# A change to a kernel

A Trainium2 kernel in Tile. Each change is traced through the code before it is run; then its result is given, and at the end why.

## The inputs

From the reference program:

~~~python
D_MODEL = 1024
BATCH = 1
SEQ = 256
DEPTH = 1
D_SSM = 512
SSM_GROUP = 16
N_SSM_GROUPS = D_SSM // SSM_GROUP
SSM_STATE = 64
N_ATT_HEADS = 8
ATT_HEAD_DIM = 64
D_ATT = N_ATT_HEADS * ATT_HEAD_DIM
D_MIX = D_SSM + D_ATT
D_IN_PROJ = D_SSM + 3 * D_ATT
MOBA_BLOCK = 256
MOBA_TOPK = 3
Q_CHUNK = 32
PEER_HEADS = 8
PEER_KEY_DIM = 256
PEER_HALF = PEER_KEY_DIM // 2
PEER_N_KEYS = 128
PEER_N_EXPERTS = PEER_N_KEYS * PEER_N_KEYS
PEER_TOPK = 16
TOKEN_CHUNK = 128
LN_EPS = 1e-5
DN_ALPHA = (2.0 * DEPTH) ** 0.25
DN_BETA = (8.0 * DEPTH) ** -0.25
NEG = -1e30
kernel_name = "hymba_s5_moba_peer_deepnorm"
~~~

The reference program's inputs, by name, type and shape:

~~~text
x: float32 [1, 256, 1024]
w_in: float32 [1, 1024, 2048]
ssm_a_re: float32 [1, 32, 64]
ssm_a_im: float32 [1, 32, 64]
ssm_log_dt: float32 [1, 32]
ssm_b_re: float32 [1, 32, 64, 16]
ssm_b_im: float32 [1, 32, 64, 16]
ssm_c_re: float32 [1, 32, 16, 64]
ssm_c_im: float32 [1, 32, 16, 64]
ssm_d: float32 [1, 32, 16]
ssm_w_glu: float32 [1, 512, 512]
w_out: float32 [1, 1024, 1024]
ln1_g: float32 [1, 1024]
ln1_b: float32 [1, 1024]
peer_w_q: float32 [1, 1024, 2048]
peer_sub_keys: float32 [1, 8, 2, 128, 128]
peer_u: float32 [1, 16384, 1024]
peer_v: float32 [1, 16384, 1024]
ln2_g: float32 [1, 1024]
ln2_b: float32 [1, 1024]
~~~

## The kernel

This version passes the check below. Parts that the changes do not touch are left out, as marked.

~~~python
import math
from contextlib import ExitStack
from itertools import chain
import concourse.bass as bass
import concourse.tile as tile
from concourse import mybir
F32 = mybir.dt.float32
F32R = mybir.dt.float32r
BF = mybir.dt.bfloat16
F16 = mybir.dt.float16
I32 = mybir.dt.int32
U32 = mybir.dt.uint32
AF = mybir.ActivationFunctionType
OP = mybir.AluOpType
AX = mybir.AxisListType
PSUM = bass.MemoryType.PSUM
D = 1024
T = 256
ND = D // 128
NPAIR = 16
NCH = 64
NK = 128
NHEAD = 8
TOPK = 16
LN_EPS = 1e-5
ALPHA = 2.0 ** 0.25
LOG2E = 1.0 / math.log(2.0)
LN2_HI = 0.693359375
LN2_LO = math.log(2.0) - LN2_HI
SC = (0.5 ** (1.0 / 3.0) * 3.0 / 8.0) ** 0.2
GSC = 2.0 ** 14
MAGIC = 1.5 * 2.0 ** 23
PI2_1 = 6.28125
PI2_2 = math.floor((2.0 * math.pi - PI2_1) * 2.0 ** 20) / 2.0 ** 20
PI2_3 = 2.0 * math.pi - PI2_1 - PI2_2
NEGBIG = -1e30
def f32(ap):
    return ap.bitcast(F32)
CFG = dict(order='mask prm zero u par b q min e1 k e0 rt c0 c kin rot s0 v a0 s1 a0 o0 a1 a1 a1 a1 a0 a0 a1 a0 o1 glu',
           u='VVVP',
           q='PPPV',
           k='VPVV',
           v='PPPV',
           glu='VV',
           wo='VPPPVVVV',
           post='VV',
           yt='AAAAVVVVVVVPVVVV',
           sst=0,
           late=[7],
           cp='PP')
def layer(ctx, tc, I, out, tap=None, upto=None):
    nc = tc.nc
    V, S, P, PE = nc.vector, nc.scalar, nc.gpsimd, nc.tensor
    const = ctx.enter_context(tc.tile_pool(name="const", bufs=1))
    stream = ctx.enter_context(tc.tile_pool(name="stream", bufs=1))
    RAWB, HIB, LOB = 4, 3, 3
    def load(src):
        raw = stream.tile([128, 1024], F32, tag="raw", bufs=RAWB, name="raw")
        nc.sync.dma_start(raw, src.rearrange("p a b -> p (a b)") if len(src.shape) == 3 else src)
        return raw
    def split(raw, eng=V, hi=None, lo=None):
        if hi is None:
            hi = stream.tile([128, 1024], F32R, tag="hi", bufs=HIB, name="hi")
            lo = stream.tile([128, 1024], F32R, tag="lo", bufs=LOB, name="lo")
        S.copy(hi, raw)
        eng.tensor_tensor(lo, raw, f32(hi), op=OP.subtract)
        return hi, lo
    ident = const.tile([128, 128], F32, name="ident")
    iotal = const.tile([128, TOPK, TOPK], BF, name="iotal")
    i1T = const.tile([128, T], F16, name="i1T")
    i2T = const.tile([128, T], F16, name="i2T")
    gT = const.tile([128, 2, T], F16, name="gT")
    GT = 8
    iotaq = const.tile([128, 128, 2], F16, name="iotaq")
    dram = ctx.enter_context(tc.tile_pool(name="dram", bufs=1, space=bass.MemoryType.DRAM))
    res_d = dram.tile([2, 128, D], F32, name="res_d")
    with tc.tile_pool(name="ip", bufs=1) as ip:
        di = ip.tile([128, 128], I32, name="di")
        P.iota(di, pattern=[[1, 128]], base=0, channel_multiplier=-1)
        V.tensor_scalar(ident, di, 0.0, None, op0=OP.is_equal)
        P.iota(iotaq, pattern=[[1, 128], [0, 2]], base=0, channel_multiplier=0,
               allow_small_or_imprecise_dtypes=True)
        P.iota(iotal, pattern=[[1, TOPK], [0, TOPK]], base=0, channel_multiplier=0,
               allow_small_or_imprecise_dtypes=True)
    ps = ctx.enter_context(tc.tile_pool(name="ps", bufs=1, space=PSUM))
    def pbank(shape):
        return ps.tile(shape, F32, tag="w", bufs=4, name="pw")
    def sbank(shape):
        return ps.tile(shape, F32, tag="s", bufs=2, name="psb")
    def abank(shape):
        return ps.tile(shape, F32, tag="a", bufs=2, name="pa")
    with ExitStack() as px:
        keep = px.enter_context(tc.tile_pool(name="keep", bufs=1))
        mixh = keep.tile([128, 8, T], F32R, name="mixh")
        mixl = keep.tile([128, 8, T], F32R, name="mixl")
        def wload(src, eng=V):
            return split(load(src), eng)
        with ExitStack() as mx:
            sb = mx.enter_context(tc.tile_pool(name="sb", bufs=1))
            def eng(g, i):
                return P if CFG[g][i] == "P" else V
            prm = sb.tile([128, 1088], F32, name="prm")
            xTh = const.tile([128, ND, T], F32R, tag="xh", name="xTh")
            xTl = const.tile([128, ND, T], F32R, tag="xl", name="xTl")
            def w_in(blk, q):
                return I["w_in"][blk, :, 2 * q:2 * q + 2, :]
            def halves_of(raw, src):
                src = src.rearrange("p a b -> p (a b)")
                for h in range(2):
                    c = slice(512 * h, 512 * h + 512)
                    yield nc.sync.dma_start(raw[:, c], src[:, c])
            raws = [stream.tile([128, 1024], F32, tag="raw", bufs=RAWB, name="raw") for _ in range(2)]
            for _ in zip(halves_of(raws[0], I["xT"][:, 0:4, :]), halves_of(raws[1], w_in(0, 0))):
                pass
            x2 = load(I["xT"][:, 4:8, :])
            w0 = [stream.tile([128, 1024], F32R, tag=t, bufs=n, name=t)
                  for t, n in (("hi", HIB), ("lo", LOB))]
            xv = [x.rearrange("p a t -> p (a t)") for x in (xTh, xTl)]
            for h in range(2):
                c = slice(512 * h, 512 * h + 512)
                split(raws[0][:, c], V, xv[0][:, c], xv[1][:, c])
                split(raws[1][:, c], eng("u", 0), w0[0][:, c], w0[1][:, c])
            split(x2, V, xv[0][:, 1024:], xv[1][:, 1024:])
            ahead = {(0, 0): w0}
            U = sb.tile([128, NPAIR, 2, 32], F32, name="U")
            Uv = U.rearrange("p a b c -> p a (b c)")
            qk = sb.tile([128, 2, 4, T], F32, name="qk")
            def tokproj(blk, pt, eng):
                for q in range(4):
                    hi, lo = ahead.get((blk, q)) or wload(w_in(blk, q), eng[q])
                    for x, w in ((xTh, hi), (xTl, hi), (xTh, lo)):
                        for k in range(2):
                            for b in range(2):
                                d = 2 * q + k
                                PE.matmul(pt[b], x[:, d, 128 * b:128 * b + 128],
                                          w[:, 512 * k:512 * k + 512],
                                          start=d == 0 and x is xTh and w is hi,
                                          stop=d == 7 and w is lo)
            def chproj(blk, scale, eng):
                pt = [pbank([128, 2, T])[:, 0] for _ in range(4)]
                for q in range(4):
                    hi, lo = wload(w_in(blk, q), eng[q])
                    for x, w in ((xTh, hi), (xTl, hi), (xTh, lo)):
                        for k in range(2):
                            d = 2 * q + k
                            for m in range(4):
                                c = slice(512 * k + 128 * m, 512 * k + 128 * m + 128)
                                PE.matmul(pt[m], w[:, c], x[:, d],
                                          start=d == 0 and x is xTh and w is hi,
                                          stop=d == 7 and w is lo)
                for m in range(4):
                    S.activation(qk[:, blk - 1, m], pt[m], AF.Copy, scale=scale)
            pw = sb.tile([128, 40, NPAIR], F32, name="pw")
            pi = sb.tile([128, NPAIR], I32, name="pi")
            Lam = sb.tile([128, 2, NPAIR, 4], F32, name="Lam")
            LamB = sb.tile([128, 2, NPAIR, 3], F32, name="LamB")
            nreg = [0]
            def reg():
                nreg[0] += 1
                return pw[:, nreg[0] - 1]
            def tt(a, b, op, o=None):
                o = reg() if o is None else o
                V.tensor_tensor(o, a, b, op=op)
                return o
            def mul(a, b, o=None):
                return tt(a, b, OP.mult, o)
            def ts(a, s1, op0, s2=None, op1=None, o=None):
                o = reg() if o is None else o
                if op1 is None:
                    V.tensor_scalar(o, a, s1, None, op0=op0)
                else:
                    V.tensor_scalar(o, a, s1, s2, op0=op0, op1=op1)
                return o
            def stt(a, s, b, op0, op1, o=None):
                o = reg() if o is None else o
                V.scalar_tensor_tensor(o, a, s, b, op0=op0, op1=op1)
                return o
            t0, t1, t2 = reg(), reg(), reg()
            def exp_(x):
                x = ts(x, -87.0, OP.max, 88.0, OP.min, o=t0)
                k = ts(x, LOG2E, OP.mult, MAGIC, OP.add, o=t1)
                k = ts(k, MAGIC, OP.subtract, o=t1)
# ... lines 183 to 189 left out
                V.tensor_copy(pi, e)
                return stt(a, 1.0, f32(pi), OP.add, OP.mult)
            def sincos(th):
                n = ts(th, 1.0 / (2.0 * math.pi), OP.mult, MAGIC, OP.add, o=t1)
# ... lines 194 to 211 left out
                co = ts(co, -2.0, OP.mult, 1.0, OP.add, o=co)
                return si, co
            def cmul(ar, ai, br, bi, dst=(None, None)):
                rr = mul(ar, br, o=dst[0])
                ii = mul(ai, bi, o=t0)
                rr = tt(rr, ii, OP.subtract, o=rr)
                ri = mul(ar, bi, o=dst[1])
                ir = mul(ai, br, o=t0)
                ri = tt(ri, ir, OP.add, o=ri)
                return rr, ri
            def lam(k):
                return Lam[:, 0, :, k - 1], Lam[:, 1, :, k - 1]
            def s5_params():
                are, aim, ldt = (prm[:, 16 * n:16 * n + 16] for n in range(3))
                dt = exp_(ldt)
                rho = exp_(mul(are, dt))
# ... lines 228 to 250 left out
                w2 = cmul(co, si, co, si)
                w4 = cmul(*w2, *w2, dst=(rot[:, 0, :, 0], rot[:, 1, :, 0]))
                return (fr, fi), r4
            Bbd = sb.tile([128, 2, NPAIR, 4, 32], F32, name="Bbd")
            Cbd = sb.tile([128, 2, NPAIR, 5, 32], F32, name="Cbd")
            MinT = sb.tile([128, 2, NPAIR, 128], F32, name="MinT")
            Kin = sb.tile([128, NPAIR, 128], F32, name="Kin")
            big = [sb.tile([128, 1024], F32, name=f"big{n}") for n in range(4)]
            rot = sb.tile([128, 2, NPAIR, NCH], F32, name="rot")
            def bc(x, n):
                return x[:, :, None].to_broadcast([128, NPAIR, n])
            def powers(L, n, xr, xi, dst, k0, sg, EE, tmp):
                v = [b[:, :256 * n].rearrange("p (a k h) -> p a k h", k=n, h=16) for b in tmp]
                sh = [128, NPAIR, n, 16]
                lr, li = (L[:, i, :, :, None].to_broadcast(sh) for i in range(2))
                if sg < 0:
                    nl = sb.tile([128, NPAIR, n], F32, name="nl")
# ... lines 268 to 270 left out
                for i, (a, b) in enumerate(((xr, xi), (xi, xr))):
                    E = EE[i]
                    p, q = (v[(2 * i + k) % len(v)] for k in range(2))
                    E.tensor_tensor(p, a, nlr if i and sg < 0 else lr, op=OP.mult)
                    E.tensor_tensor(q, b, li, op=OP.mult)
                    for g in range(2):
                        sl = slice(64 * g, 64 * g + 64)
                        o = dst[sl, i, :, k0:k0 + n, 16 * g:16 * g + 16]
                        E.tensor_tensor(o, p[sl], q[sl],
                                        op=OP.add if i and sg > 0 else OP.subtract)
            bre, bim, cre, cim = (prm[:, 48 + 256 * n:304 + 256 * n].rearrange("p (a h) -> p a h", h=16)
                                  for n in range(4))
            halves = [slice(64 * g, 64 * g + 64) for g in range(2)]
            def s5_b(f):
                Bc = sb.tile([128, 2, NPAIR, 16], F32, tag="Bc", name="Bc")
# ... lines 286 to 296 left out
            def s5_min():
                for ri in range(2):
                    for a in range(4):
                        pt = sbank([128, 4, 128])
                        for i in range(4):
                            PE.transpose(pt[:, i], Bbd[:, ri, 4 * a + i].rearrange("p j g -> p (j g)"),
                                         ident)
                        if a % 2:
                            V.tensor_copy(MinT[:, ri, 4 * a:4 * a + 4], pt)
                        else:
                            S.copy(MinT[:, ri, 4 * a:4 * a + 4], pt)
            def s5_c0():
                for i in range(2):
                    for g, sl in enumerate(halves):
                        S.activation(Cbd[sl, i, :, 0, 16 * g:16 * g + 16], (cre, cim)[i][sl],
                                     AF.Copy, scale=-1.0 if i else 1.0)
            def s5_c():
                tmp = [sb.tile([128, 1024], F32, tag=t, name="cp") for t in ("yT", "dU")]
                powers(Lam, 4, cre, cim, Cbd, 1, -1.0, (eng("cp", 0), eng("cp", 1)), tmp)
            def s5_rot():
                n = 1
                while n < NCH:
                    wr, wi = rot[:, 0, :, n - 1:n], rot[:, 1, :, n - 1:n]
                    a = [b[:, :NPAIR * n].rearrange("p (a h) -> p a h", h=n) for b in big]
                    w = [x.to_broadcast([128, NPAIR, n]) for x in (wr, wi)]
                    src = [rot[:, i, :, 0:n] for i in range(2)]
                    V.tensor_tensor(a[0], src[0], w[0], op=OP.mult)
                    V.tensor_tensor(a[1], src[1], w[1], op=OP.mult)
                    V.tensor_tensor(rot[:, 0, :, n:2 * n], a[0], a[1], op=OP.subtract)
                    V.tensor_tensor(a[2], src[0], w[1], op=OP.mult)
                    V.tensor_tensor(a[3], src[1], w[0], op=OP.mult)
                    V.tensor_tensor(rot[:, 1, :, n:2 * n], a[2], a[3], op=OP.add)
                    n *= 2
            Rt = sb.tile([128, NPAIR, NCH], F32, name="Rt")
            def s5_rt(r4):
                S.copy(Rt[:, :, 1:], bc(r4, NCH - 1))
            def s5_kin():
                Dd = sb.tile([128, 2, T], F32, tag="prob", bufs=2, name="Dd")
                Dd = Dd[0:32].rearrange("p a b -> p (a b)").rearrange("p (a g) -> p a g", g=32)
                V.tensor_tensor(Dd, ident[0:32, None, 0:32].to_broadcast([32, NPAIR, 32]),
                                prm[0:32, 1072:1088, None].to_broadcast([32, NPAIR, 32]), op=OP.mult)
                for a in range(4):
                    pt = pbank([128, 4, 128])
                    for i in range(4):
                        m = 4 * a + i
                        for ri in range(2):
                            PE.matmul(pt[0:32, i], Bbd[:, ri, m, 3],
                                      Cbd[:, ri, m, 0:4].rearrange("p j g -> p (j g)"),
                                      start=ri == 0, stop=ri == 1)
# ... lines 346 to 354 left out
            def s5_e(h):
                e = [(sbank, abank)[h]([128, 8, NCH]) for _ in range(2)]
                for ri in range(2):
                    for a in range(8):
                        PE.matmul(e[ri][:, a], MinT[:, ri, 8 * h + a], Uv[:, 8 * h + a],
                                  start=True, stop=True)
                return e
            def s5_scan(h, e, Sst):
                er, ei = e
                sl = slice(8 * h, 8 * h + 8)
                c_, s_ = rot[:, 0, sl], rot[:, 1, sl]
                V.tensor_tensor(b4[0][:, sl], er, c_, op=OP.mult)
                V.tensor_tensor(b4[1][:, sl], ei, s_, op=OP.mult)
# ... lines 368 to 370 left out
                V.tensor_tensor(b4[2][:, sl], b4[2][:, sl], b4[3][:, sl], op=OP.subtract)
                fl = slice(512 * h, 512 * h + 512)
                for d in (1, 3):
                    V.tensor_tensor_scan(big[d][:, fl], Rt.rearrange("p a c -> p (a c)")[:, fl],
                                         big[d - 1][:, fl], 0.0, op0=OP.mult, op1=OP.add)
                zr, zi = b4[1][:, sl], b4[3][:, sl]
                E = CFG["post"][h]
# ... lines 378 to 380 left out
                E = P if E == "P" else V
                x = b4[0][:, sl] if E is V else zx[:, 0, sl]
                y = b4[2][:, sl] if E is V else zx[:, 1, sl]
                E.tensor_tensor(x, zr, s_, op=OP.mult)
                E.tensor_tensor(y, zi, c_, op=OP.mult)
                E.tensor_tensor(Sst[:, 1, sl, 1:], x, y, op=OP.add)
            def s5_out(h, Sst, yT):
                pt = sbank([128, 8, NCH])
                for i in range(8):
                    a = 8 * h + i
                    PE.matmul(pt[:, i], Kin[:, a], Uv[:, a], start=True, stop=False)
                    for ri in range(2):
                        PE.matmul(pt[:, i], Cbd[:, ri, a, 1:5].rearrange("p j g -> p (j g)"),
                                  Sst[:, ri, a, 0:NCH], start=False, stop=ri == 1)
                yb = big[0][:, 512 * h:512 * h + 512]
                Y = big[0].rearrange("p (k q b c) -> p k q b c", q=4, b=2, c=32)
                S.activation(yb, pt.rearrange("p a c -> p (a c)"), AF.Gelu_apprx_tanh)
                for j in range(4):
                    for q in range(4):
                        o, i = (yT[32 * q:32 * q + 32, 2 * h:2 * h + 2, :, j, :],
                                Y[32 * j:32 * j + 32, 2 * h:2 * h + 2, q])
                        e = CFG["yt"][4 * j + q]
                        S.copy(o, i) if e == "A" else (P if e == "P" else V).tensor_copy(o, i)
            def glu(yT):
                yv = yT.rearrange("p k b j c -> p k (b j c)")
                yh = sb.tile([128, 4, T], F32R, tag="big2", name="yh")
                yl = sb.tile([128, 4, T], F32R, tag="big3", name="yl")
                for h in range(2):
                    sl = slice(2 * h, 2 * h + 2)
                    S.copy(yh[:, sl], yv[:, sl])
                    V.tensor_sub(yl[:, sl], yv[:, sl], f32(yh[:, sl]))
                W = [wload(I["w_glu"][:, 2 * i:2 * i + 2, :], eng("glu", i)) for i in range(2)]
                for m in range(4):
                    pt = sbank([128, 2, T])[:, 0]
                    for k in range(4):
                        hi, lo = W[k // 2]
                        c = slice(512 * (k % 2) + 128 * m, 512 * (k % 2) + 128 * m + 128)
                        PE.matmul(pt, hi[:, c], yh[:, k], start=k == 0, stop=False)
                        PE.matmul(pt, hi[:, c], yl[:, k], start=False, stop=False)
                        PE.matmul(pt, lo[:, c], yh[:, k], start=False, stop=k == 3)
                    sg = big[1][:, 256 * m:256 * m + 256]
                    S.activation(sg, pt, AF.Tanh, scale=0.5)
                    V.scalar_tensor_tensor(sg, sg, 1.0, yv[:, m], op0=OP.add, op1=OP.mult)
                    S.activation(mixh[:, m], sg, AF.Copy, scale=0.5)
                    V.scalar_tensor_tensor(mixl[:, m], sg, 0.5, f32(mixh[:, m]), op0=OP.mult,
                                           op1=OP.subtract)
            mb = sb.tile([128, 128], BF, name="mb")
            identb = sb.tile([128, 128], BF, name="identb")
            def masks():
                pq = sb.tile([128, 1], F32, name="pq")
                kp = sb.tile([128, 4, 32], F32, name="kp")
                P.iota(kp, pattern=[[1, 4], [4, 32]], base=0, channel_multiplier=0,
                       allow_small_or_imprecise_dtypes=True)
                for j in range(4):
                    P.iota(pq[32 * j:32 * j + 32], pattern=[[0, 1]], base=j, channel_multiplier=4,
                           allow_small_or_imprecise_dtypes=True)
                V.tensor_scalar(mb, kp.rearrange("p j c -> p (j c)"), pq, NEGBIG,
                                op0=OP.is_gt, op1=OP.mult)
                V.tensor_copy(identb, ident)
            rs = sb.tile([128, 2, 8], F32, name="rs")
            def attend(b, vn):
                nk = b + 1
                w = 128 * nk
                po = pbank([128, 8, 64])
                for n in range(4):
                    heads = [4 * (n // 2) + n % 2 + 2 * i for i in range(2)]
                    r = slice(64 * (n % 2), 64 * (n % 2) + 64)
                    pt = pbank([128, 2, T])
                    for i, h in enumerate(heads):
                        for kb in range(nk):
                            o = pt[:, i, 128 * kb:128 * kb + 128]
                            PE.matmul(o, qk[r, 0, h // 2, 128 * b:128 * b + 128],
                                      qk[r, 1, h // 2, 128 * kb:128 * kb + 128],
                                      start=True, stop=kb != b)
                            if kb == b:
                                PE.matmul(o, identb, mb, start=False, stop=True)
                    mx_ = sb.tile([128, 2], F32, tag="mx", bufs=2, name="mx_")
                    V.tensor_reduce(mx_, pt[:, :, :w], axis=AX.X, op=OP.max, negate=True)
                    p = sb.tile([128, 2, T], F32, tag="prob", bufs=2, name="p")
                    for i, h in enumerate(heads):
                        S.activation(p[:, i, :w], pt[:, i, :w], AF.Exp, bias=mx_[:, i:i + 1],
                                     accum_out=rs[:, b, h:h + 1])
                    pp = abank([128, 2, T])
                    for i in range(2):
                        for kb in range(nk):
                            PE.transpose(pp[:, i, 128 * kb:128 * kb + 128],
                                         p[:, i, 128 * kb:128 * kb + 128], ident)
                    pT = sb.tile([128, 2, T], F32, tag="pT", bufs=2, name="pT")
                    S.copy(pT[:, :, :w], pp[:, :, :w])
                    for i, h in enumerate(heads):
                        for kb in range(nk):
                            PE.matmul(po[:, h], pT[:, i, 128 * kb:128 * kb + 128],
                                      vn[:, kb, 64 * h:64 * h + 64],
                                      start=kb == 0, stop=kb == nk - 1)
                    yield
                ri = sb.tile([128, 8], F32, tag="ri", bufs=2, name="ri")
                V.reciprocal(ri, rs[:, b])
                att = sb.tile([128, 512], F32, tag="Bc", bufs=1, name="att")
                V.tensor_tensor(att.rearrange("p (h d) -> p h d", d=64), po,
                                ri[:, :, None].to_broadcast([128, 8, 64]), op=OP.mult)
                pt = pbank([128, 4, 128])
                for k in range(4):
                    PE.transpose(pt[:, k], att[:, 128 * k:128 * k + 128], ident)
                tk = slice(128 * b, 128 * b + 128)
                S.copy(mixh[:, 4:, tk], pt)
                V.tensor_sub(mixl[:, 4:, tk], pt, f32(mixh[:, 4:, tk]))
            M = {}
            zx = sb.tile([128, 2, NPAIR, NCH], F32, tag="zx", name="zx") if "P" in CFG["post"] else None
            def do(w):
                if w == "prm":
                    nc.sync.dma_start(prm, I["prm"])
                elif w == "zero":
                    V.memset(Bbd, 0.0)
                    P.memset(Cbd, 0.0)
                    P.memset(Kin, 0.0)
                    P.memset(Rt[:, :, 0:1], 0.0)
                elif w == "u":
                    pu = [pbank([128, 512]) for _ in range(2)]
                    tokproj(0, pu, [eng("u", q) for q in range(4)])
                    for b in range(2):
                        V.transpose(U[:, :, b, :], pu[b].rearrange("p (a g) -> p a g", g=32))
                elif w == "q":
                    chproj(1, 0.125, [eng("q", q) for q in range(4)])
                elif w == "k":
                    chproj(2, 1.0, [eng("k", q) for q in range(4)])
                elif w == "v":
                    pv = [pbank([128, 512]) for _ in range(2)]
                    tokproj(3, pv, [eng("v", q) for q in range(4)])
                    M["v"] = vn = sb.tile([128, 2, 512], F32, tag="dU", name="vn")
                    for b in range(2):
                        S.copy(vn[:, b], pv[b])
                elif w == "par":
                    M["p"] = s5_params()
                elif w == "b":
                    s5_b(M["p"][0])
                elif w == "c0":
                    s5_c0()
                elif w == "c":
                    s5_c()
                elif w == "rt":
                    s5_rt(M["p"][1])
                elif w == "rot":
                    s5_rot()
                elif w == "min":
                    s5_min()
                elif w == "kin":
                    s5_kin()
                elif w in ("e0", "e1"):
                    M[w] = s5_e(int(w[1]))
                elif w in ("s0", "s1"):
                    if "S" not in M:
                        M["S"] = sb.tile([128, 2, NPAIR, NCH + 1], F32, tag="Sst" if CFG["sst"] else "Bbd", name="Sst")
                        P.memset(M["S"][:, :, :, 0:1], 0.0)
                    s5_scan(int(w[1]), M["e" + w[1]], M["S"])
                elif w in ("o0", "o1"):
                    if "y" not in M:
                        M["y"] = sb.tile([128, 4, 2, 4, 32], F32, tag="yT", name="yT")
                    s5_out(int(w[1]), M["S"], M["y"])
                elif w == "mask":
                    masks()
                elif w in ("a0", "a1"):
                    if w not in M:
                        M[w] = attend(int(w[1]), M["v"])
                    next(M[w], None)
                elif w == "glu":
                    glu(M["y"])
                else:
                    raise ValueError(w)
            for w in CFG["order"].split():
                do(w)
            if tap:
                tap("U", U); tap("yT", M["y"]); tap("qk", qk); tap("Sst", M["S"]); tap("mixh", f32(mixh))
            po = [[pbank([128, 512]) for _ in range(2)] for _ in range(2)]
            LATE = CFG["late"]
            W3 = sb.tile([128, 4, 1024], F32R, tag="MinT", name="W3")
            def out_mm(b, k, w, cs=(0, 1)):
                tk = slice(128 * b, 128 * b + 128)
                hi, lo = w
                for j, (x, y) in enumerate(((mixh, hi), (mixl, hi), (mixh, lo))):
                    for c in cs:
                        PE.matmul(po[b][c], x[:, k, tk], y[:, 512 * c:512 * c + 512],
                                  start=k == 4 and j == 0, stop=k == 3 and j == 2)
            W = {}
            for k in (4, 5, 6, 7):
                if k in LATE:
                    r = W3[:, 2 * (k - 6):2 * (k - 6) + 2]
                    W[k] = split(load(I["w_out"][:, k, :]), eng("wo", k), r[:, 0], r[:, 1])
                else:
                    W[k] = wload(I["w_out"][:, k, :], eng("wo", k))
                for b in range(1 if k in LATE else 2):
                    out_mm(b, k, W[k])
            for k in range(2):
                W[k] = wload(I["w_out"][:, k, :], eng("wo", k))
            W2 = sb.tile([128, 4, 1024], F32R, tag="Bbd", name="W2")
            for k in range(2):
                W[2 + k] = split(load(I["w_out"][:, 2 + k, :]), eng("wo", 2 + k), W2[:, 2 * k], W2[:, 2 * k + 1])
            gz = sb.tile([128, 4, D], F32, tag="Cbd", name="gz")
            g1 = gz[:, 0:2]
            for i, n in enumerate(("ln1_g", "ln1_b")):
                nc.sync.dma_start(g1[:, i], I[n].to_broadcast([128, D]))
            h1b = sb.tile([128, 2, D], F32, tag="rot", name="h1b")
            xh = const.tile([128, ND, T], F32R, tag="xh", name="xh")
            xl = const.tile([128, ND, T], F32R, tag="xl", name="xl")
            st = {}
            def ln_stats(b):
                xn = load(I["xn"][b])
                z = gz[:, 2 + b]
                for c in range(2):
                    V.scalar_tensor_tensor(z[:, 512 * c:512 * c + 512], xn[:, 512 * c:512 * c + 512],
                                           ALPHA, po[b][c], op0=OP.mult, op1=OP.add)
                st[b] = norm_stats(nc, sb, z)
            def ln_apply(b):
                mean, nstd = st[b]
                z, h1 = gz[:, 2 + b], h1b[:, b]
                for c in range(2):
                    cs = slice(512 * c, 512 * c + 512)
                    S.activation(h1[:, cs], z[:, cs], AF.Identity, bias=mean, scale=-1.0)
                    P.tensor_tensor(h1[:, cs], h1[:, cs], g1[:, 0, cs], op=OP.mult)
                for c in range(2):
                    cs = slice(512 * c, 512 * c + 512)
                    V.scalar_tensor_tensor(h1[:, cs], h1[:, cs], nstd, g1[:, 1, cs], op0=OP.mult,
                                           op1=OP.add)
                    pt = st[b, c] = sbank([128, 4, 128])
                    for i in range(4):
                        k = 4 * c + i
                        PE.transpose(pt[:, i], h1[:, 128 * k:128 * k + 128], ident)
                    S.copy(xh[:, 4 * c:4 * c + 4, 128 * b:128 * b + 128], pt)
                nc.sync.dma_start(res_d[b], h1)
                if tap:
                    tap(f"h1_{b}", h1)
            def ln_low(b):
                for c in range(2):
                    o = slice(4 * c, 4 * c + 4), slice(128 * b, 128 * b + 128)
                    V.tensor_sub(xl[:, o[0], o[1]], st[b, c], f32(xh[:, o[0], o[1]]))
            for k in range(4):
                out_mm(0, k, W[k])
# ... lines 617 to 625 left out
    if upto == 'mixer':
        return
    actp = ctx.enter_context(tc.tile_pool(name="actp", bufs=1))
    HALF = NK // 2
    act = [None, None]
    act[0] = actp.tile([128, HALF, T], F32, tag="a0", name="act0")
    with ExitStack() as rx:
        sb = rx.enter_context(tc.tile_pool(name="rt", bufs=1))
        sco = sb.tile([128, 2, 16, NK], F32, name="sco")
        tops = [sb.tile([128, 16, TOPK], F32, tag="tops", bufs=2, name="tops") for _ in range(2)]
        topi = [sb.tile([128, 16, TOPK], U32, tag="topi", bufs=2, name="topi") for _ in range(2)]
        def top16(vals, idx, src, n, tag):
            tmp = sb.tile([128, n], F32, tag=tag, bufs=2, name="tmp")
            V.max(vals[:, 0:8], src)
            V.max_index(idx[:, 0:8], vals[:, 0:8], src)
            V.match_replace(tmp, vals[:, 0:8], src, -3.0e38)
            V.max(vals[:, 8:16], tmp)
            V.max_index(idx[:, 8:16], vals[:, 8:16], tmp)
        EARLY = 16
        PACE = lambda i: 1
        keys = sb.tile([128, 16, NK], F32, name="keys")
        nc.sync.dma_start(keys, I["keys"])
        def scores(hc, qT):
            for b in range(2):
                pss = pbank([128, NK])
                PE.matmul(pss, qT[:, 128 * b:128 * b + 128], keys[:, hc], start=True, stop=True)
                S.copy(sco[:, b, hc], pss)
                if hc < EARLY:
                    top16(tops[b][:, hc], topi[b][:, hc], sco[:, b, hc], NK, "t1")
        late = None
        for hc in range(16):
            hi, lo = split(load(I["w_q"][hc]), P if hc in (0, 1, 2) or hc % 4 == 3 else V)
            pt = abank([128, 2, T])[:, 0]
            dense(PE, pt, hi, lo, xh, xl, xl if hc == 0 else lo)
            qT = sb.tile([128, T], F32, tag="qT", bufs=2, name="qT")
            S.copy(qT, pt)
# ... lines 662 to 667 left out
        def u_pair(i):
            pt = sbank([128, 2, T])
            for r in range(2):
                hi, lo = split(load(I["u"][i + r]), P if r else V)
                dense(PE, pt[:, r], hi, lo, xh, xl)
            S.activation(act[0][:, i:i + 2], pt, AF.Gelu_apprx_tanh)
        gn = sb.tile([128, 2, 128], F32, name="gn")
        i1n = sb.tile([128, 2, 128], F32, name="i1n")
        i2n = sb.tile([128, 2, 128], F32, name="i2n")
        def route(b):
            for hc in range(EARLY, 16):
                yield top16(tops[b][:, hc], topi[b][:, hc], sco[:, b, hc], NK, "t1")
            topf = sb.tile([128, 16, TOPK], BF, tag="topf", bufs=1, name="topf")
            V.tensor_copy(topf, topi[b])
            cand = sb.tile([128, 8, 16, 16], F32, tag="c0", bufs=1, name="cand")
            tv = tops[b].rearrange("p (h c) k -> p h c k", c=2)
            fv = topf.rearrange("p (h c) k -> p h c k", c=2)
            sh = [128, 8, 16, 16]
            yield V.tensor_tensor(cand, tv[:, :, 0, :, None].to_broadcast(sh),
                                  tv[:, :, 1, None, :].to_broadcast(sh), op=OP.add)
            best = sb.tile([128, 8, 16], F32, tag="best", bufs=1, name="best")
            pos = sb.tile([128, 8, 16], U32, tag="pos", bufs=1, name="pos")
            for h in range(8):
                yield top16(best[:, h], pos[:, h], cand[:, h].rearrange("p a b -> p (a b)"), 256, "t2")
            ab = sb.tile([128, 2, 8, 16], U32, tag="ab", bufs=1, name="ab")
            abf = sb.tile([128, 2, 8, 16], BF, tag="abf", bufs=1, name="abf")
            V.tensor_scalar(ab[:, 0], pos, 4, None, op0=OP.logical_shift_right)
            V.tensor_scalar(ab[:, 1], pos, 15, None, op0=OP.bitwise_and)
            yield V.tensor_copy(abf, ab)
            for c, dst in ((0, i1n), (1, i2n)):
                eq = sb.tile(sh, BF, tag="c1", bufs=1, name="eq")
                yield V.tensor_tensor(eq, abf[:, c, :, None, :].to_broadcast(sh),
                                      iotal[:, None].to_broadcast(sh), op=OP.is_equal)
                yield V.tensor_tensor(eq, eq, fv[:, :, c, :, None].to_broadcast(sh), op=OP.mult)
# ... lines 702 to 705 left out
            df = sb.tile([128, 8, 16], F32, tag="df", bufs=1, name="df")
# ... lines 707 to 709 left out
            sm = sb.tile([128, 8], F32, tag="sm", bufs=1, name="sm")
# ... lines 711 to 720 left out
            gr = sb.tile([128, 128], F32, tag="gr", bufs=1, name="gr")
# ... lines 722 to 731 left out
        for _ in routing:
            pass
    actp1 = ctx.enter_context(tc.tile_pool(name="actp1", bufs=1))
    act[1] = actp1.tile([128, HALF, T], F32, tag="a1", name="act1")
    with tc.tile_pool(name="gk", bufs=1) as gk:
        def gates(t0, done):
            t = slice(t0, t0 + GT)
            sh = [128, GT // 2, 128, 2]
            o1 = gk.tile(sh, F16, tag="o1", bufs=2, name="o1")
            eq = gk.tile(sh, F16, tag="eq", bufs=1, name="eq")
            o2 = gk.tile([128, 2] + sh[1:], F16, tag="o2", bufs=2, name="o2")
            io = iotaq[:, None].to_broadcast(sh)
            def over(x):
                return x.rearrange("p (a b) -> p a b", b=2)[:, :, None, :].to_broadcast(sh)
# ... lines 746 to 765 left out
        def spread(n, total, done):
            return min(total, -(-total * (n + 1) // done))
        made = 0
        for n in range(HALF // 2):
# ... lines 770 to 783 left out
            raw = gk.tile([128, 2, T], F32, tag="ga", bufs=2, name="ga")
            S.activation(raw[:, :, :m1], pt[:, :, :m1], AF.Gelu_apprx_tanh)
            P.tensor_tensor(a[:, :, :m1], a[:, :, :m1], raw[:, :, :m1], op=OP.mult)
    wk = ctx.enter_context(tc.tile_pool(name="wk", bufs=1))
    acc = [[pbank([128, 512]) for _ in range(2)] for _ in range(2)]
    def v_split(half, i, own=None):
        hi, lo, wh, wl = own or (None, None) + tuple(
            wk.tile([128, T], F32R, tag=t, bufs=2, name=t) for t in ("wh", "wl"))
        hi, lo = split(load(I["v"][half * HALF + i]), V, hi, lo)
        S.copy(wh, act[half][:, i])
        V.tensor_sub(wl, act[half][:, i], f32(wh))
        return hi, lo, wh, wl
    def v_mm(b, t, first, last, cs=(0, 1)):
        hi, lo, wh, wl = t
        tk = slice(128 * b, 128 * b + 128)
        for j, (x, w) in enumerate(((wh, hi), (wl, hi), (wh, lo))):
            for c in cs:
                PE.matmul(acc[b][c], x[:, tk], w[:, 512 * c:512 * c + 512],
                          start=first and j == 0, stop=last and j == 2)
    def v_tile(half, i):
        t = v_split(half, i)
        for b in range(2):
            v_mm(b, t, half == 0 and i == 0, False)
    for i in range(HALF):
        v_tile(0, i)
    tail = actp.tile([128, HALF, T], F32, tag="a0", name="tail")
# ... lines 810 to 813 left out
    LAST = 4
    for i in range(HALF - LAST):
        v_tile(1, i)
    xs = [const.tile([128, 2, 1024], F32R, tag=t, name="vx") for t in ("xh", "xl")]
    last = [v_split(1, HALF - LAST + i, None if i < 2 else
                    (xs[0][:, i - 2], xs[1][:, i - 2]) + tuple(
                        wk.tile([128, T], F32R, tag=t, bufs=2, name="wx") for t in ("wx", "wy")))
            for i in range(LAST)]
    st = {}
    def ln_stats(b):
        z = tl[:, 4 + 2 * b]
        for c in range(2):
            V.scalar_tensor_tensor(z[:, 512 * c:512 * c + 512], tl[:, 2 + b, 512 * c:512 * c + 512],
                                   ALPHA, acc[b][c], op0=OP.mult, op1=OP.add)
        st[b] = norm_stats(nc, wk, z)
# ... lines 829 to 832 left out
        for e, lo, hi in parts:
# ... lines 834 to 836 left out
        for e, lo, hi in parts:
# ... lines 838 to 852 left out
    ln_apply(1)
def dense(PE, pt, hi, lo, xh, xl, last=None, beside=None):
    order = [(hi, xh), (hi, xl), (lo, xh)]
    if last is xl:
        order = [(hi, xh), (lo, xh), (hi, xl)]
    for n, (w, x) in enumerate(order):
        for d in range(ND):
            PE.matmul(pt, w[:, 128 * d:128 * d + 128], x[:, d], start=n == 0 and d == 0,
                      stop=n == 2 and d == ND - 1)
            if beside is not None and d % 4 == 3:
                next(beside, None)
def norm_stats(nc, pool, z):
    V = nc.vector
    st = pool.tile([128, 2, 6], F32, tag="st", bufs=2, name="st")
    for c in range(2):
        V.bn_stats(st[:, c], z[:, 512 * c:512 * c + 512])
    mv = pool.tile([128, 2], F32, tag="mv", bufs=2, name="mv")
    V.bn_aggr(mv, st)
    w = pool.tile([128, 6], F32, tag="nw", bufs=2, name="w")
    wi = pool.tile([128, 1], I32, tag="nwi", bufs=2, name="wi")
# ... lines 873 to 876 left out
    V.tensor_scalar(a, y0, y0, v, op0=OP.mult, op1=OP.mult)
    V.scalar_tensor_tensor(a, a, -10.0 / 3.0 * SC ** 2, a, op0=OP.add, op1=OP.mult)
    V.scalar_tensor_tensor(y, a, 5.0 * SC ** 4, y0, op0=OP.add, op1=OP.mult)
    V.tensor_scalar(a, y, y, v, op0=OP.mult, op1=OP.mult)
    V.scalar_tensor_tensor(r, a, -3.0 * (8.0 / 3.0 * SC ** 5) ** 2, y, op0=OP.add, op1=OP.mult)
    return mv[:, 0:1], r
def layout(inp):
    import numpy as np
    A = {k: np.asarray(v) for k, v in inp.items()}
# ... lines 886 to 897 left out
    def gp(a):
        return a.reshape(NPAIR, 128).T
# ... lines 900 to 911 left out
def kernel(**inputs):
# ... lines 913 to 917 left out
    args = {k: nc.dram_tensor("in_" + k, a.shape, mybir.dt.from_np(a.dtype), kind="ExternalInput").ap()
            for k, a in arrays.items()}
    out = nc.dram_tensor("out_0", (2, 128, D), F32, kind="ExternalOutput").ap()
# ... lines 921 to 928 left out
~~~

## The check

Each version is built for the chip and then run in the instruction-level simulator with its race detector on. The run must end, and the outputs must be finite and agree with the reference within bounds. A version can fail by a data race, a semaphore race, a deadlock, NaN or inf, wrong values, a read of memory that it has not written, or a refusal by the build. The simulator fills memory that was never written with NaN and refuses most reads of bytes that still belong to an earlier tile. Tile gives a tile its slot at its first write; tiles of one tag take their slots in the order in which the code first writes them, while other ready work may be reordered; a deadlock over slots is found when the kernel is built.

## Change 1, to the kernel above

~~~diff
--- before.py
+++ after.py
@@ -36,18 +36,14 @@
 NEGBIG = -1e30
 def f32(ap):
     return ap.bitcast(F32)
-CFG = dict(order='mask prm zero u par b q min e1 k e0 rt c0 c kin rot s0 v a0 s1 a0 o0 a1 a1 a1 a1 a0 a0 a1 a0 o1 glu',
-           u='VVVP',
-           q='PPPV',
-           k='VPVV',
-           v='PPPV',
+CFG = dict(order='zero mask u par b min q rt rot e0 v e1 k c0 c kin s0 s1 a0 a0 a0 a0 o0 a1 a1 a1 a1 o1 glu',
            glu='VV',
            wo='VPPPVVVV',
            post='VV',
            yt='AAAAVVVVVVVPVVVV',
            sst=0,
            late=[7],
-           cp='PP')
+           cp='VV')
 def layer(ctx, tc, I, out, tap=None, upto=None):
     nc = tc.nc
     V, S, P, PE = nc.vector, nc.scalar, nc.gpsimd, nc.tensor
@@ -100,54 +96,45 @@
             def eng(g, i):
                 return P if CFG[g][i] == "P" else V
             prm = sb.tile([128, 1088], F32, name="prm")
-            xTh = const.tile([128, ND, T], F32R, tag="xh", name="xTh")
-            xTl = const.tile([128, ND, T], F32R, tag="xl", name="xTl")
+            xT = const.tile([128, ND, T], F32, tag="xh", name="xT")
+            nc.sync.dma_start(prm[:, 0:48], I["prm"][:, 0:48])
+            for q in range(4):
+                nc.sync.dma_start(xT[:, 2 * q:2 * q + 2], I["xT"][:, 2 * q:2 * q + 2, :])
+                if q == 0:
+                    w0 = stream.tile([128, 1024], F32, tag="raw", bufs=RAWB, name="raw")
+                    for k in range(2):
+                        nc.sync.dma_start(w0[:, 512 * k:512 * k + 512], I["w_in"][0, :, k, :])
+            nc.sync.dma_start(prm[:, 48:], I["prm"][:, 48:])
+            ahead = {(0, 0): w0}
+            spot = [0]
             def w_in(blk, q):
-                return I["w_in"][blk, :, 2 * q:2 * q + 2, :]
-            def halves_of(raw, src):
-                src = src.rearrange("p a b -> p (a b)")
-                for h in range(2):
-                    c = slice(512 * h, 512 * h + 512)
-                    yield nc.sync.dma_start(raw[:, c], src[:, c])
-            raws = [stream.tile([128, 1024], F32, tag="raw", bufs=RAWB, name="raw") for _ in range(2)]
-            for _ in zip(halves_of(raws[0], I["xT"][:, 0:4, :]), halves_of(raws[1], w_in(0, 0))):
-                pass
-            x2 = load(I["xT"][:, 4:8, :])
-            w0 = [stream.tile([128, 1024], F32R, tag=t, bufs=n, name=t)
-                  for t, n in (("hi", HIB), ("lo", LOB))]
-            xv = [x.rearrange("p a t -> p (a t)") for x in (xTh, xTl)]
-            for h in range(2):
-                c = slice(512 * h, 512 * h + 512)
-                split(raws[0][:, c], V, xv[0][:, c], xv[1][:, c])
-                split(raws[1][:, c], eng("u", 0), w0[0][:, c], w0[1][:, c])
-            split(x2, V, xv[0][:, 1024:], xv[1][:, 1024:])
-            ahead = {(0, 0): w0}
+                if (blk, q) in ahead:
+                    return ahead[blk, q]
+                t, n = (("raw", RAWB), ("hi", HIB), ("lo", LOB))[spot[0] % 3]
+                spot[0] += 1
+                w = stream.tile([128, 1024], F32, tag=t, bufs=n, name="w")
+                nc.sync.dma_start(w, I["w_in"][blk, :, 2 * q:2 * q + 2, :].rearrange("p a b -> p (a b)"))
+                return w
             U = sb.tile([128, NPAIR, 2, 32], F32, name="U")
             Uv = U.rearrange("p a b c -> p a (b c)")
             qk = sb.tile([128, 2, 4, T], F32, name="qk")
-            def tokproj(blk, pt, eng):
+            def tokproj(blk, pt):
                 for q in range(4):
-                    hi, lo = ahead.get((blk, q)) or wload(w_in(blk, q), eng[q])
-                    for x, w in ((xTh, hi), (xTl, hi), (xTh, lo)):
-                        for k in range(2):
-                            for b in range(2):
-                                d = 2 * q + k
-                                PE.matmul(pt[b], x[:, d, 128 * b:128 * b + 128],
-                                          w[:, 512 * k:512 * k + 512],
-                                          start=d == 0 and x is xTh and w is hi,
-                                          stop=d == 7 and w is lo)
-            def chproj(blk, scale, eng):
+                    w = w_in(blk, q)
+                    for k in range(2):
+                        d = 2 * q + k
+                        for b in range(2):
+                            PE.matmul(pt[b], xT[:, d, 128 * b:128 * b + 128],
+                                      w[:, 512 * k:512 * k + 512], start=d == 0, stop=d == 7)
+            def chproj(blk, scale):
                 pt = [pbank([128, 2, T])[:, 0] for _ in range(4)]
                 for q in range(4):
-                    hi, lo = wload(w_in(blk, q), eng[q])
-                    for x, w in ((xTh, hi), (xTl, hi), (xTh, lo)):
-                        for k in range(2):
-                            d = 2 * q + k
-                            for m in range(4):
-                                c = slice(512 * k + 128 * m, 512 * k + 128 * m + 128)
-                                PE.matmul(pt[m], w[:, c], x[:, d],
-                                          start=d == 0 and x is xTh and w is hi,
-                                          stop=d == 7 and w is lo)
+                    w = w_in(blk, q)
+                    for k in range(2):
+                        d = 2 * q + k
+                        for m in range(4):
+                            c = slice(512 * k + 128 * m, 512 * k + 128 * m + 128)
+                            PE.matmul(pt[m], w[:, c], xT[:, d], start=d == 0, stop=d == 7)
                 for m in range(4):
                     S.activation(qk[:, blk - 1, m], pt[m], AF.Copy, scale=scale)
             pw = sb.tile([128, 40, NPAIR], F32, name="pw")
@@ -487,26 +474,24 @@
             M = {}
             zx = sb.tile([128, 2, NPAIR, NCH], F32, tag="zx", name="zx") if "P" in CFG["post"] else None
             def do(w):
-                if w == "prm":
-                    nc.sync.dma_start(prm, I["prm"])
-                elif w == "zero":
+                if w == "zero":
                     V.memset(Bbd, 0.0)
                     P.memset(Cbd, 0.0)
                     P.memset(Kin, 0.0)
                     P.memset(Rt[:, :, 0:1], 0.0)
                 elif w == "u":
-                    pu = [pbank([128, 512]) for _ in range(2)]
-                    tokproj(0, pu, [eng("u", q) for q in range(4)])
+                    pu = [abank([128, 512]) for _ in range(2)]
+                    tokproj(0, pu)
                     for b in range(2):
                         V.transpose(U[:, :, b, :], pu[b].rearrange("p (a g) -> p a g", g=32))
                 elif w == "q":
-                    chproj(1, 0.125, [eng("q", q) for q in range(4)])
+                    chproj(1, 0.125)
                 elif w == "k":
-                    chproj(2, 1.0, [eng("k", q) for q in range(4)])
+                    chproj(2, 1.0)
                 elif w == "v":
-                    pv = [pbank([128, 512]) for _ in range(2)]
-                    tokproj(3, pv, [eng("v", q) for q in range(4)])
-                    M["v"] = vn = sb.tile([128, 2, 512], F32, tag="dU", name="vn")
+                    pv = [sbank([128, 512]) for _ in range(2)]
+                    tokproj(3, pv)
+                    M["v"] = vn = sb.tile([128, 2, 512], F32, tag="vn", name="vn")
                     for b in range(2):
                         S.copy(vn[:, b], pv[b])
                 elif w == "par":
~~~

### Trace

1. The diff, hunk by hunk.
 - `CFG`: new `order`; keys `u`, `q`, `k`, `v` go; `cp` becomes `'VV'`.
 - Input staging: `xTh`/`xTl` (tags `xh`, `xl`) become one F32 `xT` (tag `xh`). `prm` is loaded in two pieces. `w0` is a `raw` tile. `w_in` rotates over `raw`, `hi`, `lo`.
 - `tokproj`/`chproj`: single fp32 matmuls instead of three split ones.
 - `do`: `"prm"` goes; `u` uses `abank`, `v` uses `sbank`; `vn` moves from tag `dU` to a new tag `vn`.

2. Are there leftover uses of the removed names? `eng(g, i)` is still called with `"glu"`, `"wo"` and `"cp"`, all kept. `CFG["post"]`, `["yt"]`, `["sst"]` and `["late"]` are kept. The new `order` has no `prm` word, so the `ValueError` arm is not reached. Names close.

3. Who writes `prm` and `xT` before the reads? Columns 0:48 and 48: together cover all 1088. `xT` is filled by q = 0..3, planes 2q and 2q+1, so 0..7. `w0` gets k = 0 in columns 0:512 and k = 1 in 512:1024, matching the `512 * k` slices of `tokproj`. Every byte has a writer first.

4. Accumulation groups. In `tokproj`, d = 0 (q=0, k=0) has `start`, d = 3 has neither flag, and d = 7 (q=3, k=1) has `stop`. Each `pt[b]` is a full bank of 512 fp32. In `chproj` the four `pt[m]` are in separate banks. Both operands are F32 in SBUF and the moving size is 512 or 256, within one bank. The groups are sound.

5. Stream slots. `spot` gives u q=1..3: raw, hi, lo; q: raw, hi, lo, raw; v: hi, lo, raw, hi; k: lo, raw, hi, lo. If v is held back, v and k together hold hi 3 of 3, lo 3 of 3 and raw 2 of 4. All fit, so k is not blocked by v's weights.

6. PSUM slots: can `v` deadlock on tag `s`? `e0` takes both `s` banks, and `pv` follows before `s0`. `pv`'s first matmul waits for the scan's reads of `er` and `ei`. The printed reads, such as `V.tensor_tensor(b4[0][:, sl], er, c_, op=OP.mult)`, need `rot`, `b4` and `er`, none of which comes from `v`. The scan is later in the code but is ready work on another tag and may move ahead. Its middle lines are left out, but the printed ones show no cycle. `e1` takes both `a` banks after `u`'s transposes release them, and `attend` first uses `a` after `s1`. No printed line closes a loop.

7. Is there room for `vn`? It adds 4096 B, because `dU` is still allocated by `s5_c`. In bytes per partition:
 - const: 3584 + 16384 = 19968. stream: 10 × 4096 = 40960. keep: 16384. Together 77312.
 - sb, large: prm 4352, U 4096, qk 8192, pw 2560, Bbd 16384, Cbd 20480, MinT 16384, Kin 8192, big 16384, rot 8192, Bc 2048, yT 4096, dU 4096, Rt 4096, prob 4096, pT 4096 = 127744.
 - sb, small, padded to 32 B: about 2784, including `nl` and the `norm_stats` tiles.
 - Sum 207840, and with `vn` 211936. The Trainium skill's SBUF page gives about 208 KiB usable, 212992 B. About 1056 B remain. Left-out lines might hold another tile, so this fits on the printed lines with a small margin.

8. Reordered S5 work. `par` and `b` precede `min` and `rt`; `rot` precedes `e0`; `c0` and `c` precede `kin`. `Sst` takes `Bbd`'s slot at `s0`, after `kin`, the last reader of `Bbd`. The `yT` tag goes to `s5_c`'s temporary and then to `M["y"]` at `o0`, in that order. With `cp='VV'` the inputs `p[sl]` and `q[sl]` start on the same partition, so the differing-quadrant hazard does not arise. Parts of `powers` are left out. Nothing printed breaks.

9. Attention words. Each `a0` or `a1` does `next(M[w], None)` once. `attend` has `for n in range(4)` with `yield` as the last statement of the body. By hand: next 1 runs n=0 and stops at its yield; next 2 runs n=1; next 3 runs n=2; next 4 runs n=3 and stops at the fourth yield. Only next 5 leaves the loop and reaches `V.reciprocal(ri, rs[:, b])`, `att`, the transposes, and
 `S.copy(mixh[:, 4:, tk], pt)` and `V.tensor_sub(mixl[:, 4:, tk], pt, ...)`.

10. How many times is each word present? The old order has `a0` before `s1`, one after it, two after the run of `a1`, and one before `o1`: five. Its `a1` is four in a row plus one: five. The new order reads `s0 s1 a0 a0 a0 a0 o0 a1 a1 a1 a1 o1 glu`: four and four. Does something drain the generators? After `for w in CFG["order"].split(): do(w)` come `tap` and `po`; no loop exhausts `M["a0"]` or `M["a1"]`. Both tails are never emitted.

11. Does another writer fill `mixh[:, 4:8]`? `glu` writes `mixh[:, m]` and `mixl[:, m]` for m = 0..3 only. No memset touches either tile. The first consumer is the loop `for k in (4, 5, 6, 7)`, where `out_mm(b, k, W[k])` issues `PE.matmul(po[b][c], x[:, k, tk], ...)` with `x = mixh`. At k = 4, b = 0 it reads `mixh[:, 4, 0:128]`, which nothing wrote. The planes k = 5, 6, 7 and all of `mixl[:, 4:]` follow.

12. What do those bytes hold? `keep` is opened after `ip` closed. `ip` held 512 B, which would at most overlap the start of `mixh`, not planes 4..7 at offset 4096 and beyond. Fresh memory is NaN-filled, and the NaN would run through `po` into the layer norm. The unwritten read comes before that spread.

13. Weighing. The missing fifth `next` is certain on every schedule: the attention half of the mixer input is read without having been written. The narrow SBUF margin and the `s`-bank wait close on the printed lines. The forecast is a read of never-written memory at the first `out_mm` with k = 4; a report as NaN would be the same fault seen one step later.

Verdict before the run: it reads memory that it has not written, or goes out of bounds (chance of passing: 2 in 100).

### Result

The version read memory that it had not written, or went out of bounds.

~~~text
RuntimeError: Attempt to read data for sbuf tensor mixh_85 (id: 13) accessed memory that's uninitialized
~~~

## Trying a fix

Steps 9 to 11 found this fault: the message names `mixh`, whose planes 4..7 only the fifth `next` of each `attend` generator writes, as it does `mixl[:, 4:]`. The new `order` has four words each; the 85 and id 13 are labels. One more `a0` and `a1` restores both tails.

~~~diff
--- before.py
+++ after.py
@@ -37,5 +37,5 @@
 def f32(ap):
     return ap.bitcast(F32)
-CFG = dict(order='zero mask u par b min q rt rot e0 v e1 k c0 c kin s0 s1 a0 a0 a0 a0 o0 a1 a1 a1 a1 o1 glu',
+CFG = dict(order='zero mask u par b min q rt rot e0 v e1 k c0 c kin s0 s1 a0 a0 a0 a0 a0 o0 a1 a1 a1 a1 a1 o1 glu',
            glu='VV',
            wo='VPPPVVVV',
~~~

Both tails now fill their halves of planes 4..7 before `out_mm` reads them. Each takes one more `w` bank for `pt`, after the last read of `po`, and releases both. `att` reuses tag `Bc`; two `ri` slots take at most 64 B, against about 1056 B left in step 7. The build of the failing version already passed the `s`-bank wait. What remains is a value or space fault resting on left-out lines, which seems unlikely. Chance of passing: 90 in 100.

The patched version passed the check.

The run confirms that one more `a0` and `a1` cure the fault and that the build's slots and space still fit; the patched version was not run on a chip. It adds only the missing work and no extra order, and gives up no part of the change. A loop that drains `M["a0"]` and `M["a1"]` after the `order` loop would be another place to mend; it was not tried.

## Why change 1 failed

A generator that yields at the end of each of its four passes runs the code after its loop only on a fifth `next`. The rule comes from the code; the message supplies only the unwritten read. Before the change, the fifth word of each kind in `order` protected these lines.

A chip would be harmed too (not run): by the code, the matmuls would multiply leftover SBUF bytes and the attention result would be absent from the mixer output.

The trace in hindsight. The forecast before the first run was right, by the true cause. Steps 9 to 11 decided it, and they hold.

The build of the failing version completed, so the space doubt of step 7 and the slot-deadlock doubt of step 6 were settled for that version; both had leaned on left-out lines. The patched version keeps the new `vn` tag and the `sbank` use in `v`, and its pass settles both doubts with the tails included. Step 12's account of where `mixh` lies was a placement guess; the message confirms uninitialized bytes, not that placement.

To carry over. When a schedule string drives generators with one `next` per word, count the words against the yields plus one wherever the code after the last yield writes a buffer that is read later, and check whether anything drains them.
